# A change to a kernel

A Trainium2 kernel in Tile for eight cores. Each change is traced through the code before it is run; then its result is given, and at the end why.

## The inputs

From the reference program:

~~~python
D_MODEL = 1024
BATCH = 1
SEQ = 512
DEPTH = 2
ROPE_THETA = 10000.0
NORM_EPS = 1e-6
Q_BLOCK = 128
NEG_INF = -1e30
N_BRANCHES = 3
DIFF_HEADS = 4
DIFF_HEAD_DIM = 64
DIFF_V_DIM = 2 * DIFF_HEAD_DIM
DIFF_WIDTH = DIFF_HEADS * DIFF_V_DIM
DIL_PATTERNS = ((128, 1), (512, 4), (2048, 16))
DIL_HEADS = 4
DIL_HEAD_DIM = 64
DIL_WIDTH = DIL_HEADS * DIL_HEAD_DIM
MLA_HEADS = 8
MLA_NOPE_DIM = 64
MLA_ROPE_DIM = 32
MLA_V_DIM = 64
MLA_Q_LORA = 768
MLA_KV_LORA = 256
MLA_WIDTH = MLA_HEADS * MLA_V_DIM
MLP_HIDDEN = 4 * D_MODEL
IN_COLS = (2 * DIFF_HEADS * 2 * DIFF_HEAD_DIM + DIFF_WIDTH
           + len(DIL_PATTERNS) * 3 * DIL_HEADS * DIL_HEAD_DIM
           + MLA_Q_LORA + MLA_KV_LORA + MLA_ROPE_DIM
           + N_BRANCHES * D_MODEL)
kernel_name = "hybrid_gated_diff_dilated_mla_encoder"
_drawn_inputs = setup_float32
def setup_float32(seed: int = 0) -> dict:
    key = jax.random.key(0)
    ks = jax.random.split(key, 20)
    def nrm(k, shape, fan_in):
        return jax.random.normal(k, shape, jnp.float32) * (fan_in ** -0.5)
    def gain(k, shape):
        return 1.0 + 0.05 * jax.random.normal(k, shape, jnp.float32)
    return {
        "x": jax.random.normal(ks[0], (BATCH, SEQ, D_MODEL), jnp.float32),
        "w_in": nrm(ks[1], (DEPTH, D_MODEL, IN_COLS), D_MODEL),
        "b_gate": 0.01 * jax.random.normal(ks[2], (DEPTH, N_BRANCHES, D_MODEL), jnp.float32),
        "g_mix": gain(ks[3], (DEPTH, D_MODEL)),
        "diff_lambda": 0.1 * jax.random.normal(ks[4], (DEPTH, 4, DIFF_HEAD_DIM), jnp.float32),
        "g_diff": gain(ks[5], (DEPTH, DIFF_V_DIM)),
        "g_cq": gain(ks[6], (DEPTH, MLA_Q_LORA)),
        "g_ckv": gain(ks[7], (DEPTH, MLA_KV_LORA)),
        "w_uq": nrm(ks[8], (DEPTH, MLA_Q_LORA, MLA_HEADS * (MLA_NOPE_DIM + MLA_ROPE_DIM)), MLA_Q_LORA),
        "w_ukv": nrm(ks[9], (DEPTH, MLA_KV_LORA, MLA_HEADS * (MLA_NOPE_DIM + MLA_V_DIM)), MLA_KV_LORA),
        "w_o_diff": nrm(ks[10], (DEPTH, DIFF_WIDTH, D_MODEL), DIFF_WIDTH),
        "w_o_dil": nrm(ks[11], (DEPTH, DIL_WIDTH, D_MODEL), DIL_WIDTH),
        "w_o_mla": nrm(ks[12], (DEPTH, MLA_WIDTH, D_MODEL), MLA_WIDTH),
        "w_out": nrm(ks[13], (DEPTH, D_MODEL, D_MODEL), D_MODEL),
        "g_mlp": gain(ks[14], (DEPTH, D_MODEL)),
        "w_up": nrm(ks[15], (DEPTH, D_MODEL, MLP_HIDDEN), D_MODEL),
        "w_down": nrm(ks[16], (DEPTH, MLP_HIDDEN, D_MODEL), MLP_HIDDEN),
        "g_final": gain(ks[17], (D_MODEL,)),
    }
def setup_float32(seed=0):
    import zlib
    import numpy as np
    out = dict(_drawn_inputs(seed))
    spreads = {}
    factors = {'b_gate': 8.0, 'g_cq': 8.0, 'g_ckv': 8.0}
    for name, (base, spread) in spreads.items():
        noise = np.random.default_rng([zlib.crc32(name.encode()), seed]).standard_normal(out[name].shape)
        drawn = base * np.exp(spread * noise) if base else spread * noise
        out[name] = jnp.asarray(drawn.astype(out[name].dtype))
    for name, factor in factors.items():
        out[name] = (out[name] * factor).astype(out[name].dtype)
    return out
def setup_inputs():
    return {k: jnp.asarray(v).astype(jnp.bfloat16) for k, v in setup_float32(0).items()}
~~~

## The kernel

This version passes the check below. Parts that the changes do not touch are left out, as marked.

~~~python
import math
import ml_dtypes
import numpy as np
import concourse.bass as bass
from concourse import mybir
BF = mybir.dt.bfloat16
F32 = mybir.dt.float32
FH = mybir.dt.float16
I32 = mybir.dt.int32
ALU = mybir.AluOpType
AF = mybir.ActivationFunctionType
AX = mybir.AxisListType
# ... lines 13 to 21 left out
def _tables():
# ... lines 23 to 29 left out
    own = np.array([[4 * n + 2 * hf + c for c in range(2) for n in range(128)] for hf in range(2)])
    a = f64[None, :, None] * own[:, None, :]
    t["ropeo"] = np.stack([np.cos(a), np.sin(a)], 2).astype(np.float16)
    t["ropeq"] = (0.125 * np.stack([np.cos(a), np.sin(a)], 2)).astype(np.float16)
# ... lines 34 to 64 left out
def kernel(tc, ins, outs):
# ... lines 66 to 78 left out
    ):
        pe_half = nc.tensor.partition_id() % 2
        OWN = nc.tensor.snap(pe_half * 32)
# ... lines 82 to 211 left out
        def load_tables():
# ... lines 213 to 215 left out
            ropeq = cT["ropeq"] = cp.tile([128, 2, 256], FH, name="ropeq")
            dma(ropeq[:], tabs["ropeq"][bass.ds(half, 1)].rearrange("o p a n -> p (o a) n"))
# ... lines 218 to 220 left out
            ropeqk = cT["ropeqk"] = cp.tile([128, 2, 256], FH, name="ropeqk")
            dma(ropeqk[0:64], tabs["ropeq"][bass.ds(half, 1), 0:64].rearrange("o p a n -> p (o a) n"))
            dma(ropeqk[64:128], tabs["ropeo"][bass.ds(half, 1), 64:128].rearrange("o p a n -> p (o a) n"))
# ... lines 224 to 233 left out
        g0 = cp.tile([128, 16], F32, name="g0")
        gv = cp.tile([128, 40], F32, name="gv")
        def first_vector():
            gp = ps("rp", BF)
            nc.tensor.transpose(gp[:, 0:16], vec0[:], idb[0:16, 0:16])
            nc.vector.tensor_copy(g0[:], gp[:, 0:16])
# ... lines 240 to 246 left out
        def late_vectors():
# ... lines 248 to 259 left out
            for l in range(2):
                li = 0.8 - 0.6 * math.exp(-0.3 * l)
                nc.vector.scalar_tensor_tensor(
                    nlam[:, l:l + 1], lexp[:, l, 1:2], -li, lexp[:, l, 0:1], op0=ALU.add, op1=ALU.subtract
# ... lines 264 to 268 left out
        def rsqrt(a, shape, nm):
            y = ap.tile(shape, F32, name="rs_y", tag="rs_y" + nm)
            if shape[-1] <= 4:
                nc.gpsimd.tensor_tensor(y[:], a, mhalf[0:shape[0], 0:shape[1]], op=ALU.pow)
                return y
            t = ap.tile(shape, F32, name="rs_t", tag="rs_t" + nm)
            nc.vector.tensor_scalar(
                y[:].bitcast(I32), a.bitcast(I32), -0.5, MAGIC, op0=ALU.mult, op1=ALU.add
            )
            for _ in range(2):
                nc.vector.tensor_tensor(t[:], y[:], y[:], op=ALU.mult)
                nc.vector.scalar_tensor_tensor(t[:], t[:], -0.5, a, op0=ALU.mult, op1=ALU.mult)
                nc.vector.scalar_tensor_tensor(y[:], t[:], 1.5, y[:], op0=ALU.add, op1=ALU.mult)
            return y
# ... lines 283 to 285 left out
        def sent(cc, n, srcs):
            still.append((cc, n, srcs))
        def settle():
            for cc, n, srcs in still:
                cc.wait_inc(cc.sems[-1], n * nc.gpsimd.remote_dma_broadcast_local_sem_inc, acquire_for_writing=srcs,
                            block_collective=True)
            still.clear()
        def ag_send(cc, tiles, src, q, s0=0):
            return cc.remote_dma_broadcast_einops(
                tiles[q][:], src[:, 2 * q:2 * q + 2, :].rearrange("p b n -> p (b n)"),
                remote_sem=cc.sems[s0 + q], local_sem=cc.sems[-1], repeat="R p f -> S p R f")
        def alltoall(dst, src, stream, n=1):
            with tc.collective(replica_groups=G, shared_outs=[dst], sems=n, stream=stream) as cc:
                inc = cc.remote_dma_broadcast_einops(dst, src, remote_sem=cc.sems[0], rearrange="R p S f -> S p R f")
                cc.wait_inc(cc.sems[0], inc, acquire=[dst])
# ... lines 301 to 304 left out
            return tiles[k // 2][:, :, bass.ds(off + b, 32)].rearrange("p r (c j) -> p c r j", c=2)
        def clear(p_):
            nc.tensor.matmul(p_, onesb[:, 0:p_.shape[0]], zz[:, 0:p_.shape[1]], start=True, stop=False)
        b2 = cp.tile([128, 256], FH, name="b2")
        k2 = cp.tile([128, 256], FH, name="k2")
        k1 = cp.tile([128, 256], FH, name="k1")
        k0 = cp.tile([128, 512], FH, name="k0")
        nc.vector.memset(k0[64:128, :], 0.0)
        nc.vector.memset(b2[64:128, :], 0.0)
        nc.vector.memset(k2[64:128, :], 0.0)
        nc.vector.memset(k1[0:64, :], 0.0)
        osend = ap.tile([128, 8, 64], FH, name="osend")
        nc.vector.memset(osend[64:128], 0.0)
        ptags = ["pj", "sc", "tp"]
        ss = ap.tile([128, 4], F32, name="ss")
        junk = ap.tile([128, 1024], BF, name="junk", tag="fd")
        junk2 = ap.tile([128, 1024], BF, name="junk2", tag="fe")
        wcg = ap.tile([128, 2, 8, 128], BF, name="wcg", tag="mT")
        def turned(diags, dt, dst, scale, qs, engs):
            for q in qs:
                if diags is None:
                    p_ = ps(ptags[q % 3], dt)
                    pv = [p_[:, 0:512], p_[:, 512:1024]]
                else:
                    pv = [ps(ptags[(2 * q + j) % 3], dt)[:] for j in range(2)]
                for j in range(2):
                    b = 2 * q + j
                    for i in range(4):
                        o_ = pv[j][:, i * 128:(i + 1) * 128]
                        i_ = xall[i][:, b * 128:(b + 1) * 128]
                        if diags is None:
                            nc.tensor.transpose(o_, i_, idb[:])
                        else:
                            nc.tensor.matmul(o_, i_, diags[i][:], start=True, stop=True)
                for j in range(2):
                    b = 2 * q + j
                    o_ = hview(dst, b).rearrange("p r (c j) -> p r c j", c=4)
                    i_ = pv[j].rearrange("p (r j c) -> p r c j", r=8, c=4)
                    sc = g0[:, b:b + 1] if scale else 1.0
                    if engs[b] == "A":
                        nc.scalar.activation(o_, i_, AF.Copy, scale=sc)
                    elif scale:
                        nc.vector.tensor_scalar(o_, i_, sc, None, op0=ALU.mult)
                    else:
                        nc.vector.tensor_copy(o_, i_)
        def warm_up(n, tag="o"):
            p_ = ps(tag)
            for _ in range(n):
                nc.tensor.matmul(p_[:], onesb[:], zz[:], start=True, stop=True)
        xT = [ap.tile([128, 8, 128], BF, name="xT", tag=f"ag{q}") for q in range(4)]
        hn0 = ag_tiles("agn")
        dgs = [ap.tile([128, 128], FH, name="xdg", tag=f"xdg{i}") for i in range(4)]
        csend0 = ap.tile([128, 8, 64], F32, name="csend", tag="fa")
        crecv0 = ap.tile([128, 8, 64], F32, name="crecv", tag="fc")
        def first_stage():
            load_vecs()
# ... lines 361 to 377 stand in the diff
            for k in range(8):
                nc.vector.scalar_tensor_tensor(wcg[:, 1, k], W[0]["wc"][:, k], g0[:, k:k + 1], wcg[:, 0, k],
                                               op0=ALU.mult, op1=ALU.subtract)
# ... lines 381 to 387 stand in the diff
                turned(dgs, F32, hn0, True, range(2 * i, 2 * i + 2), "AAVVAAVV")
            alltoall(crecv0[:], csend0[:], "c0", 40)
        with tc.manual_schedule(engines={mybir.EngineType.DVE, mybir.EngineType.Pool}):
            first_stage()
        x = ap.tile([128, 8, 64], F32, name="x", tag="x", bufs=2)
        def own_tokens():
            xp = ps("tp", BF)
            for b in range(8):
                nc.tensor.transpose(xp[:, b * 64:(b + 1) * 64], xrow[:, b * 128:(b + 1) * 128], idb[0:64, 0:64])
            nc.vector.tensor_copy(x[:].rearrange("p b (c j) -> p b c j", c=4),
                                  xp[:, 0:512].rearrange("p (b j c) -> p b c j", b=8, c=4))
            pre.part(0, 8)
            late_vectors()
        R = slice(64, 96)
        def spread(cols, n, rows=False):
            d = ap.tile([64, n, 64], F32, name="spd", tag=f"spd{n}", bufs=2)
            src, dv_ = idb[0:64, 0:64], [d[:, i] for i in range(n)]
            if rows:
                src = src.rearrange("p (j c) -> p c j", c=4)
                dv_ = [v.rearrange("p (c j) -> p c j", c=4) for v in dv_]
            for i in range(n):
                nc.vector.tensor_scalar(dv_[i], src, cols[:, i:i + 1], None, op0=ALU.mult)
            def finish():
                p_ = ps("o")
                nc.tensor.matmul(p_[:, 0:64 * n], onesf[0:64, :], d[:].rearrange("p a b -> p (a b)"), start=True, stop=True)
                return p_[:, 0:64 * n].rearrange("p (a b) -> p a b", a=n)
            return finish
        class Pre:
            def __init__(self, x, gcol, lo):
# ... lines 417 to 423 stand in the diff
                    self.rsn = ap.tile([128, 8, 64], F32, name="rsn")
            def part(self, b0, b1):
                bs = slice(b0, b1)
                g = bc(g0[:, self.gcol + b0:self.gcol + b1], 64)
# ... lines 428 to 437 stand in the diff
            def own_stats(self):
                ms = ap.tile([64, 1], F32, name="ms")
                nc.vector.tensor_scalar(ms[:], self.ssx[:] if self.lo else self.sp[0:64, 0:1], 1.0 / 1024, 1e-6,
                                        op0=ALU.mult, op1=ALU.add)
                rc = rsqrt(ms[:], [64, 1], "a")
                self.em = ap.tile([64, 1], F32, name="em")
                nc.vector.tensor_scalar(self.em[:], ms[:], 1e-6, None, op0=ALU.mult)
                self.rows = spread(rc, 1, self.lo)
            def own_rows(self):
                rp = self.rows()
                if self.lo:
                    self.rs = rp[:, 0, :]
                else:
                    rs = ap.tile([128, 64], F32, name="rs")
                    nc.vector.tensor_copy(rs[:], rp[:, 0, :])
                    self.rs = rs[:]
            def stats(self):
                self.own_rows()
                with tc.collective(replica_groups=G, shared_outs=[self.rsn[:]], sems=1, stream="r") as cc:
                    inc = cc.remote_dma_broadcast_einops(self.rsn[:], self.rs, remote_sem=cc.sems[0], repeat="R p f -> S p R f")
                    cc.wait_inc(cc.sems[0], inc, acquire=[self.rsn[:]])
            def normed(self):
                self.h = h = ap.tile([128, 8, 64], FH, name="h", tag="hn")
                for q in range(2):
                    bs = slice(4 * q, 4 * q + 4)
                    nc.gpsimd.tensor_tensor(h[:, bs], self.hi[:, bs], bcm(self.rs, 4), op=ALU.mult)
                hn = [ap.tile([128, 8, 128], FH, name="agn", tag=f"agn{q}") for q in range(4)]
                with tc.collective(replica_groups=G, shared_outs=[t[:] for t in hn], sems=5, stream="hn") as cc:
                    for q in range(4):
                        inc = ag_send(cc, hn, h, q)
                    for q in range(4):
                        cc.wait_inc(cc.sems[q], inc, acquire=[hn[q][:]])
                sent(cc, 4, [h[:]])
                return hn
            def factors(self):
                rso = ap.tile([128, 2, 8, 16], F32, name="rso")
                nc.scalar.activation(rso[:], self.rsn[:, :, bass.ds(AOWN, 32)].rearrange("p r (c j) -> p c r j", c=2), AF.Copy)
                return self.rsn[:].rearrange("p r n -> p (r n)"), rso[:].rearrange("p c r j -> p (c r j)")
        def mla_c(l, pre, ht):
            w = W[l]
            cps = ps("pj")
            for k in range(8):
                nc.tensor.matmul(cps[:], w["wc"][:, k], hview(ht, k), start=(k == 0), stop=(k == 7))
            csend = ap.tile([128, 8, 64], F32, name="csend", tag="fa")
            nc.scalar.activation(csend[:].rearrange("p b n -> p (b n)"), cps[:], AF.Copy)
            crecv = ap.tile([128, 8, 64], F32, name="crecv", tag="fc")
            alltoall(crecv[:], csend[:], "c1")
            return crecv
        def mla_k(l, pre):
            krp = ps("tp")
            wkr = W[l]["wkr"]
            nc.scalar.activation(wkr[:, :, 32:48], wkr[:, :, 16:32], AF.Copy)
            nc.scalar.activation(wkr[:, :, 48:64], wkr[:, :, 0:16], AF.Copy)
            wkr = W[l]["wkr"]
# ... lines 492 to 497 stand in the diff
            rs = pre.rs
            kt1 = ap.tile([128, 64], F32, name="kt1")
            kt2 = ap.tile([128, 64], F32, name="kt2")
            nc.vector.tensor_tensor(kt1[R], krp[R, 0:64], ropem[R, 0], op=ALU.mult)
            nc.vector.tensor_tensor(kt2[R], krp[96:128, 0:64], ropem[R, 1], op=ALU.mult)
            kr = ap.tile([128, 64], F32, name="kr")
            nc.vector.tensor_tensor(kr[R], kt1[R], kt2[R], op=ALU.add)
            krs = ap.tile([32, 2, 64], FH, name="krs")
            if pre.lo:
                nc.vector.tensor_tensor(kr[R], kr[R], rs[R], op=ALU.mult)
                nc.vector.tensor_copy(krs[:, 0], kr[R])
                krh = ap.tile([128, 64], F32, name="krh")
                nc.vector.tensor_copy(krh[R], krs[:, 0])
                nc.vector.tensor_tensor(krs[:, 1], kr[R], krh[R], op=ALU.subtract)
            else:
                nc.vector.tensor_tensor(krs[:, 0], kr[R], rs[R], op=ALU.mult)
            return krs
        def mla_sq(l, crecv):
            prec = l == 0
            c3 = crecv[:]
            csq = ap.tile([128, 8, 64], F32 if prec else BF, name="csq", tag="fd" if prec else "sq")
            nc.scalar.activation(csq[:], c3, AF.Square)
            go_after(crecv[0:1, 0, 0:1], "A", lambda: load[l]("wo"))
            wuq = W[l]["wuq"]
            nc.scalar.activation(wuq[:, :, 96:112], wuq[:, :, 80:96], AF.Copy)
            nc.scalar.activation(wuq[:, :, 112:128], wuq[:, :, 64:80], AF.Copy)
            cg = ap.tile([128, 8, 64], F32, name="cg", tag="fa")
            nc.vector.tensor_tensor(cg[:], c3, bc(gv[:, 24 + 8 * l:32 + 8 * l], 64), op=ALU.mult)
            return csq, cg
        def mla_norm(l, csq, cg, em):
            prec = l == 0
            sp = ps("o")
            on = onesf[:, 0:1] if prec else onec[:]
            if prec:
                css = ap.tile([128, 2, 64], F32, name="css")
                nc.vector.reduce_sum(css[:, 0], csq[:, 0:6].rearrange("p b n -> p n b"), axis=AX.X)
                nc.vector.reduce_sum(css[:, 1], csq[:, 6:8].rearrange("p b n -> p n b"), axis=AX.X)
                for i in range(2):
                    nc.tensor.matmul(sp[0:64, i:i + 1], css[:, i], on, start=True, stop=True)
            else:
                for b in range(8):
                    i = b // 6
                    nc.tensor.matmul(sp[0:64, i:i + 1], csq[:, b], on, start=(b in (0, 6)), stop=(b in (5, 7)))
            mc = ap.tile([64, 2], F32, name="msc")
            nc.vector.scalar_tensor_tensor(mc[:, 0:1], sp[0:64, 0:1], 1.0 / 768, em[:], op0=ALU.mult, op1=ALU.add)
            nc.vector.scalar_tensor_tensor(mc[:, 1:2], sp[0:64, 1:2], 1.0 / 256, em[:], op0=ALU.mult, op1=ALU.add)
            return spread(rsqrt(mc[:], [64, 2], "c"), 2)
        def mla_norm2(l, rows, cg):
            prec = l == 0
            rs = rows()
            ch = ap.tile([128, 8, 64], FH, name="ch", tag="ch")
            tgt = ap.tile([128, 8, 64], F32, name="cf", tag="fb") if prec else ch
            nc.vector.tensor_tensor(tgt[:, 6:8], cg[:, 6:8], bcm(rs[:, 1], 2), op=ALU.mult)
            nc.vector.tensor_tensor(tgt[:, 0:6], cg[:, 0:6], bcm(rs[:, 0], 6), op=ALU.mult)
            terms, tiles = [ch], [ag_tiles()]
            if prec:
                cl = ap.tile([128, 8, 64], FH, name="cl", tag="lo")
                nc.vector.tensor_copy(ch[:], tgt[:])
                nc.vector.tensor_tensor(cl[:], tgt[:], ch[:], op=ALU.subtract)
                terms.append(cl)
                tiles.append(ag_tiles("al"))
            return terms, tiles
        def mla_send(l, terms, tiles, krs):
            nr = 64 * len(terms)
            krr = ap.tile([32, 8, 128], FH, name="krr", tag="krr")
# ... lines 563 to 573 stand in the diff
            sent(cc, len(flat) + 1, [t[:] for t in terms] + [krs[:]])
            return krv
        def mla_qkv(l, tiles, krv):
            w = W[l]
            prec = l == 0
            wuq = w["wuq"]
            nt = 2 if prec else 1
            mq = ap.tile([128, 2, 512], FH, name="mq")
            kc = ap.tile([128, 2, 512], FH, name="kc")
            mvx = ap.tile([128, 512], FH, name="mvx")
            for i in range(nt):
                nc.gpsimd.tensor_copy(kc[R, i].rearrange("p (r n) -> p r n", r=8), krv[:, :, i * 64:(i + 1) * 64])
            go_after(krv[0:1, 0, 0:1], "P", lambda: load[l]("second"))
            kvp = ps("pj")
            for i in range(2 * nt):
                nc.tensor.matmul(kvp[:], w["wkv"][:, i % 2], hview(tiles[i // 2], 6 + i % 2), start=(i == 0), stop=(i == 2 * nt - 1))
            nc.scalar.activation(kc[0:64, 0], kvp[0:64], AF.Copy)
            nc.scalar.activation(mvx[64:128], kvp[64:128], AF.Copy)
            qp = ps("pj")
            for i in range(6 * nt):
                nc.tensor.matmul(qp[:], wuq[:, i % 6], hview(tiles[i // 6], i % 6), start=(i == 0), stop=(i == 6 * nt - 1))
            sc = 96.0 ** -0.5
            nc.scalar.activation(mq[0:64, 0], qp[0:64], AF.Copy, scale=sc)
            qt1 = ap.tile([128, 512], F32, name="qt1", tag="fc")
            qt2 = ap.tile([128, 512], F32, name="qt2", tag="fe")
            nc.vector.tensor_tensor(qt1[R], qp[R], ropemq[R, 0], op=ALU.mult)
            nc.vector.tensor_tensor(qt2[R], qp[96:128], ropemq[R, 1], op=ALU.mult)
            if prec:
                qf = ap.tile([128, 512], F32, name="qf", tag="fb")
                nc.vector.tensor_tensor(qf[R], qt1[R], qt2[R], op=ALU.add)
                nc.vector.tensor_tensor(kc[0:64, 1], kvp[0:64], kc[0:64, 0], op=ALU.subtract)
                nc.vector.scalar_tensor_tensor(mq[0:64, 1], qp[0:64], sc, mq[0:64, 0], op0=ALU.mult, op1=ALU.subtract)
                nc.gpsimd.tensor_copy(mq[R, 0], qf[R])
                nc.gpsimd.tensor_tensor(mq[R, 1], qf[R], mq[R, 0], op=ALU.subtract)
            else:
                nc.vector.tensor_tensor(mq[R, 0], qt1[R], qt2[R], op=ALU.add)
            return mq, kc, mvx
        def scaled(pp, nt, rsv):
            xs = ap.tile([128, 512], FH, name="rp_x", bufs=5)
            nc.vector.tensor_tensor(xs[:, 0:nt], pp[:, 0:nt], rsv, op=ALU.mult)
            return xs
        def plain(pp, nt):
            xs = ap.tile([128, 512], FH, name="rp_x", bufs=5)
            nc.scalar.activation(xs[:, 0:nt], pp[:, 0:nt], AF.Copy)
            return xs
        def pre_rot(xs, nt, ctab, stab, np_=128):
            t1 = ap.tile([128, 512], FH, name="rp_1", tag="rp_1", bufs=3)
            t2 = ap.tile([128, 512], FH, name="rp_2", bufs=3)
            nc.gpsimd.tensor_tensor(t1[0:np_, 0:nt], xs[0:np_, 0:nt], ctab, op=ALU.mult)
            nc.vector.tensor_tensor(t2[0:np_, 0:nt], xs[0:np_, 0:nt], stab, op=ALU.mult)
            return t1, t2
        def rot(t12, nt, outs_, np_=128, tag="rp"):
            t1, t2 = t12
            rp = ps(tag)
            nc.tensor.matmul(rp[0:np_, 0:nt], cT["idh"][0:np_, 0:np_], t1[0:np_, 0:nt], start=True, stop=False)
            nc.tensor.matmul(rp[0:np_, 0:nt], cT["perm"][0:np_, 0:np_], t2[0:np_, 0:nt], start=False, stop=True)
            for dst, rows in outs_:
                nc.scalar.activation(dst, rp[rows, 0:nt], AF.Copy)
        def layer(l, x, pre, ht):
# ... lines 633 to 637 left out
            perm, idh, ropen, ropeq, ropek0, ropeqk, mask0, mask12 = (
                cT[k][:] for k in ("perm", "idh", "ropen", "ropeq", "ropek0", "ropeqk", "mask0", "mask12"))
            wl = w["wl"]
            os4 = osend[:].rearrange("p s (a c j) -> p s a c j", a=2, c=2)
            def proj(cols, rhs_fn, n, m=128, tag="pj"):
                p_ = ps(tag)
                for k in range(8):
                    nc.tensor.matmul(p_[0:m, 0:n], cols(k), rhs_fn(k), start=(k == 0), stop=(k == 7))
                return p_
            def pair(i):
                return lambda k: wl[:, k, i:i + 2, :].rearrange("p a d -> p (a d)")
            own = lambda k: hcls(hn, k, OWN)
# ... lines 650 to 652 left out
            dk = ap.tile([128, 512], FH, name="dk")
            dq = ap.tile([128, 256], FH, name="dq")
            b1 = ap.tile([128, 256], FH, name="b1")
# ... lines 656 to 670 left out
            def softmax(sps, pb):
                nms = []
                for s_, n in sps:
                    m_ = small("nm")
                    nc.vector.reduce_max(m_[:], s_, axis=AX.X, negate=True)
                    nms.append(m_)
# ... lines 677 to 681 left out
                for s_, n in sps:
# ... lines 683 to 685 left out
                    ls.append(li)
                return ls
            def diag(ls, neg=False):
                lr = ls[0]
                if len(ls) == 2:
                    lr = small("lr")
                    nc.vector.tensor_tensor(lr[:], ls[0][:], ls[1][:], op=ALU.add)
# ... lines 693 to 720 left out
            def s_diff(qt):
                for sub in range(2):
                    rows = slice(64 * sub, 64 * sub + 64)
                    sp = ps("sc")
                    nc.tensor.matmul(sp[:], dq[rows, qt * 128:(qt + 1) * 128], dk[rows, :], start=True, stop=True)
# ... lines 726 to 735 left out
                at = ap.tile([128, 4, 128], FH, name="at", bufs=2)
                transposed([a[0], b[0]], st["Dd", qt], range(4), at[:], "A" if qt else "V")
                st["at", qt] = at
            def v_diff(qt):
                if qt == 0:
                    st["op"] = ps("o")
                    st["ss"] = small("ss", 2)
# ... lines 743 to 746 left out
                nc.scalar.activation(osq[:], op[:, qt * 128:(qt + 1) * 128], AF.Square, accum_out=st["ss"][:, qt:qt + 1])
            def n_diff():
                msd = small("msd", 2)
                nc.vector.tensor_scalar(msd[:], st["ss"][:], 1.0 / 128, 1e-6, op0=ALU.mult, op1=ALU.add)
                st["rd"] = rsqrt(msd[:], [128, 2], "d")
# ... lines 752 to 762 left out
            def s_dil(c2):
                qs = slice(c2 * 128, (c2 + 1) * 128)
                s0, s1 = ps("sc"), ps("sc")
                nc.tensor.matmul(s0[:], b1[:, qs], k0[:], start=True, stop=False)
                nc.tensor.matmul(s0[:], idb[:], mask0[:, c2], start=False, stop=True)
                nc.tensor.matmul(s1[:, 0:128], b1[:, qs], k1[:, qs], start=True, stop=False)
# ... lines 769 to 789 left out
                for kt in range(4):
                    nc.tensor.transpose(vt[:, kt * 64:(kt + 1) * 64], mvx[64:128, kt * 128:(kt + 1) * 128],
                                        idh[64:128, 64:128])
                mv = st["mv"] = ap.tile([128, 4, 64], FH, name="mv")
                nc.vector.tensor_copy(mv[:].rearrange("p a b -> p (a b)"), vt[:, 0:256])
            def s_mla(qt):
                sp = ps("pj")
                pairs = [(0, 0)] if l == 1 else [(0, 0), (1, 0), (0, 1)]
                for i, (a_, b_) in enumerate(pairs):
                    nc.tensor.matmul(sp[:], mq[0:96, a_, qt * 128:(qt + 1) * 128], kc[0:96, b_],
                                     start=(i == 0), stop=(i == len(pairs) - 1))
                pb = ap.tile([128, 512], FH, name="pb", tag="pb", bufs=4)
                st["M", qt] = (pb, softmax([(sp[:], 512)], pb))
            def t_mla(qt):
                transposed([st["M", qt][0]], st["Md", qt], range(4), mT[:, :, qt, :], "AVAV"[qt])
            def v_mla(qt):
                if qt == 0:
                    st["om"] = ps("o")
                om = st["om"]
                qs = slice(qt * 128, (qt + 1) * 128)
                for kt in range(4):
                    nc.tensor.matmul(om[0:64, qs], st["mv"][:, kt], mT[:, kt, qt, :], start=(kt == 0), stop=(kt == 3))
                if qt == 3:
                    nc.vector.tensor_copy(omsend[:, 0:4, :].rearrange("p a b -> p (a b)"), om[0:64, 0:256])
                    nc.scalar.activation(omsend[:, 4:8, :].rearrange("p a b -> p (a b)"), om[0:64, 256:512], AF.Copy)
            gs = {"n": 0}
            def fill(n):
                for _ in range(n):
                    i, k = divmod(gs["n"], 8)
                    if k == 0:
                        gs["p"] = ps("rp")
                    nc.tensor.matmul(gs["p"][:], w["wg"][:, i, k], hview(hn, k), start=(k == 0), stop=(k == 7))
                    if k == 7:
                        nc.scalar.activation(gsend[:, :, i, :], gs["p"][:].rearrange("p (s n) -> p s n", s=8), AF.Tanh,
                                             bias=hb[:, 3 * l + i:3 * l + i + 1], scale=0.5)
                    gs["n"] += 1
            if l == 0:
                other_vectors()
            crecv = crecv0 if l == 0 else mla_c(l, pre, ht)
            if l == 1:
                pre.stats()
                hn = pre.normed()
                rsn, rso = pre.factors()
            pp = proj(lambda k: w["wd"][:, 1, k], lambda k: hview(hd, k), 512)
            x_dk = plain(pp, 512) if l == 0 else scaled(pp, 512, rsn)
            pp = proj(lambda k: w["wd"][:, 0, k], lambda k: hcls(hd, k, OWN), 256, tag="sc")
            x_dq = plain(pp, 256) if l == 0 else scaled(pp, 256, rso)
            if l == 0:
                jk = ap.tile([64, 1024], BF, name="jk", tag="fd")
                pre.ssx = ap.tile([64, 1], F32, name="ssx")
                nc.scalar.activation(jk[:], xrow[:], AF.Square, accum_out=pre.ssx[:])
                pre.own_stats()
            pp = proj(lambda k: w["wd"][:, 2, k], lambda k: hview(hd, k), 512, tag="sc")
            t_dk = pre_rot(x_dk, 512, ropen[:, 0], ropen[:, 1])
            t_dq = pre_rot(x_dq, 256, ropeq[:, 0], ropeq[:, 1])
            vx = plain(pp, 512) if l == 0 else scaled(pp, 512, rsn)
            if l == 0:
# ... lines 847 to 870 stand in the diff
            pp = ps("pj")
            for i, fn in enumerate((own, oth)):
                for k in range(8):
                    nc.tensor.matmul(pp[:, i * 256:(i + 1) * 256], pair(6)(k), fn(k), start=(k == 0), stop=(k == 7))
                if i == 0:
                    rot(t_b2, 256, [(b2[0:64], slice(0, 64)), (k1[64:128], slice(64, 128))])
                    rot(t_k2, 256, [(k2[0:64], slice(0, 64))], np_=64, tag="tp")
                    s_diff(0)
            x0v = plain(pp, 512)
            t_k0 = pre_rot(x0v, 512, ropek0[:, 0], ropek0[:, 1], np_=64)
            pp = proj(lambda k: wl[:, k, 8], own, 256, m=64)
            x1v = ap.tile([64, 256], FH, name="x1v")
            nc.scalar.activation(x1v[:], pp[0:64, 0:256], AF.Copy)
            d_diff(0)
            fill(4)
            t_diff(0)
            s_diff(1)
            fill(4)
            d_diff(1)
            rot(t_k0, 512, [(k0[0:64, :], slice(0, 64))], np_=64, tag="tp")
            mq, kc, mvx = mla_qkv(l, mtiles, krv)
            vp, vp1 = ps("tp", FH), ps("tp", FH)
            for i in range(8):
                if i < 4:
                    src, rows = x0v[64:128, i * 128:(i + 1) * 128], slice(64, 128)
                elif i < 6:
                    src, rows = x2v[64:128, (i - 4) * 128:(i - 3) * 128], slice(64, 128)
                else:
                    src, rows = x1v[:, (i - 6) * 128:(i - 5) * 128], slice(0, 64)
                nc.tensor.transpose((vp1 if i >= 6 else vp)[:, i * 64:(i + 1) * 64], src, idh[rows, rows])
            for t_, a_, b_ in ((vp, 0, 6), (vp1, 6, 8)):
                nc.scalar.activation(lv[:, a_:b_].rearrange("p a d -> p (a d)"), t_[:, a_ * 64:b_ * 64], AF.Copy)
            with tc.manual_schedule(engines={mybir.EngineType.DVE}):
                v_diff(0)
                t_diff(1)
                s_dil(0)
                if l == 0:
                    fill(8)
                s_mla(0)
                s_mla(1)
                if l == 1:
                    fill(8)
                v_diff(1)
                d_dil(0)
                n_diff()
                s_dil(1)
                t_dil(0)
                d_mla(0)
                d_mla(1)
                n_diff2()
                s_mla(2)
                s_mla(3)
                vt_mla()
                fill(4)
                t_mla(0)
                t_mla(1)
                d_dil(1)
# ... lines 928 to 944 left out
            for e in range(2):
                er = slice(64 * e, 64 * e + 64)
# ... lines 947 to 952 left out
            for b in range(8):
                cb = slice(b * 128, (b + 1) * 128)
                nb_ = slice(b * 64, (b + 1) * 64)
                for hh in range(4):
                    nc.tensor.matmul(y0[:, nb_], w["woa"][:, hh, cb], orv[:, hh, :, 0, :], start=(hh == 0), stop=(hh == 3))
            for b in range(8):
                cb = slice(b * 128, (b + 1) * 128)
                nb_ = slice(b * 64, (b + 1) * 64)
# ... lines 961 to 970 left out
            nc.vector.scalar_tensor_tensor(m0[:], g4[:, :, 0, :], 1.0, v3(y0), op0=ALU.add, op1=ALU.mult)
            nc.vector.scalar_tensor_tensor(m1[:], g4[:, :, 1, :], 1.0, v3(y1), op0=ALU.add, op1=ALU.mult)
            nc.vector.tensor_tensor(m0[:], m0[:], m1[:], op=ALU.add)
# ... lines 974 to 977 left out
            for b in range(8):
                cb = slice(b * 128, (b + 1) * 128)
# ... lines 980 to 983 left out
            sq2 = ap.tile([128, 8, 64], BF, name="sq2", tag="sq")
# ... lines 985 to 987 left out
            with tc.manual_schedule(engines={mybir.EngineType.DVE}):
                for i in range(2):
                    bs = slice(4 * i, 4 * i + 4)
                    nc.vector.scalar_tensor_tensor(m2[:, bs], g4[:, bs, 2, :], 1.0, h3(y2[i]), op0=ALU.add, op1=ALU.mult)
                    nc.vector.tensor_tensor(mg[:, bs], m0[:, bs], m2[:, bs], op=ALU.add)
# ... lines 993 to 999 left out
                for i in range(2):
                    for j in range(2):
                        bs = slice(4 * i + 2 * j, 4 * i + 2 * j + 2)
                        nc.vector.scalar_tensor_tensor(x2[:, bs], h3(xo[i])[:, 2 * j:2 * j + 2], 0.5, x[:, bs],
                                                       op0=ALU.mult, op1=ALU.add)
                    for j in range(2):
                        q = 2 * i + j
                        bs = slice(2 * q, 2 * q + 2)
                        nc.vector.tensor_tensor(h2[:, bs], x2[:, bs], bc(gv[:, 8 * l + 2 * q:8 * l + 2 * q + 2], 64), op=ALU.mult)
            h2t = ag_tiles()
            with tc.collective(replica_groups=G, shared_outs=[t[:] for t in h2t], sems=5, stream="h2") as cc:
                for q in range(4):
                    inc = ag_send(cc, h2t, h2, q)
                for q in range(4):
                    cc.wait_inc(cc.sems[q], inc, acquire=[h2t[q][:]])
# ... lines 1015 to 1032 left out
            nc.vector.tensor_scalar(r2[:], sp2[:, 0:64], 1.0 / 1024, 1e-6, op0=ALU.mult, op1=ALU.add)
# ... lines 1034 to 1048 left out
            with tc.collective(replica_groups=G, shared_outs=[t[:] for t in recvs], sems=5, stream="p") as cc:
                for q in range(4):
# ... lines 1051 to 1057 left out
                    inc = cc.remote_dma_broadcast_einops(
                        recvs[q][:], sends[q][:].rearrange("p s b n -> p s (b n)"), remote_sem=cc.sems[q],
                        local_sem=cc.sems[-1], rearrange="R p S f -> S p R f")
                for q in range(4):
                    cc.wait_inc(cc.sems[q], inc, acquire=[recvs[q][:]])
            sent(cc, 4, [t[:] for t in sends])
            t3 = ap.tile([128, 8, 64], F32, name="t3", tag="fb")
            def total(q):
                bs = slice(2 * q, 2 * q + 2)
# ... lines 1067 to 1070 left out
                nc.vector.tensor_tensor(x3[:, bs], t3[:, bs], x2[:, bs], op=ALU.add)
            if l == 1:
                return x3, total
            pre = Pre(x3, 8, False)
            ht = ag_tiles()
            with tc.collective(replica_groups=G, shared_outs=[t[:] for t in ht], sems=5, stream="h") as cc:
                for q in range(4):
                    total(q)
                    pre.part(2 * q, 2 * q + 2)
                    inc = ag_send(cc, ht, pre.hi, q)
                    if q:
                        pre.sums(2 * q - 2, 2 * q)
                pre.sums(6, 8)
                for q in range(4):
                    cc.wait_inc(cc.sems[q], inc, acquire=[ht[q][:]])
            pre.own_stats()
            settle()
            sent(cc, 4, [pre.hi[:]])
            return x3, pre, ht
        pre = Pre(x, 0, True)
        x, pre, ht = layer(0, x, pre, xT)
        x, total = layer(1, x, pre, ht)
        hf = ap.tile([128, 8, 64], FH, name="hf", tag="hsend")
        sq = ap.tile([128, 8, 64], BF, name="sqx", tag="sq")
        st = ps("o")
        fp_ = [ps("pj", FH), ps("sc", FH)]
        def turn(q):
            for b in range(2 * q, 2 * q + 2):
                nc.tensor.transpose(fp_[b // 4][0:64, (b % 4) * 128:(b % 4 + 1) * 128], hf[:, b], cT["idh"][:])
                nc.tensor.matmul(st[0:64, 0:1], sq[:, b], onec[:], start=(b == 0), stop=(b == 7))
        for q in range(4):
            bs = slice(2 * q, 2 * q + 2)
# ... lines 1103 to 1106 left out
            nc.scalar.activation(sq[:, bs].rearrange("p b (j c) -> p b c j", c=4),
# ... lines 1108 to 1112 left out
        nc.vector.tensor_scalar(ms[:], st[0:64, 0:1], 1.0 / 1024, 1e-6, op0=ALU.mult, op1=ALU.add)
        rs = rsqrt(ms[:], [64, 1], "f")
# ... lines 1115 to 1120 left out
        with tc.collective(replica_groups=G, shared_outs=fr, sems=NF, stream="f") as cc:
            for i in range(NF):
                cs = slice(i * wf, (i + 1) * wf)
# ... lines 1124 to 1127 left out
                inc = cc.remote_dma_broadcast_einops(fr[i], fsend[:, cs], remote_sem=cc.sems[i], repeat="R p f -> S p R f")
            for i in range(NF):
                cc.wait_inc(cc.sems[i], inc, acquire=[fr[i]])
# ... lines 1131 to 1134 left out
~~~

## The check

Each version is built for the chip and then run in the instruction-level simulator with its race detector on. The run must end, and the outputs must be finite and agree with the reference within bounds. A version can fail by a data race, a semaphore race, a deadlock, NaN or inf, wrong values, a read of memory that it has not written, or a refusal by the build. The simulator fills memory that was never written with NaN and refuses most reads of bytes that still belong to an earlier tile. Tile gives a tile its slot at its first write; tiles of one tag take their slots in the order in which the code first writes them, while other ready work may be reordered; a deadlock over slots is found when the kernel is built.

## Change 1, to the kernel above

~~~diff
--- before.py
+++ after.py
@@ -361,17 +361,21 @@
             warm_up(8)
             first_vector()
             rst = []
+            def row_factors(i):
+                mst = ap.tile([128, 2], F32, name=f"mst{i}")
+                nc.vector.tensor_scalar(mst[:], ss[:, 2 * i:2 * i + 2], 1.0 / 1024, 1e-6, op0=ALU.mult, op1=ALU.add)
+                rst.append(rsqrt(mst[:], [128, 2], f"t{i}"))
             for i in range(4):
                 if i % 2 == 0:
                     nc.scalar.activation(junk[:], xall[i][:], AF.Square, accum_out=ss[:, i:i + 1])
                 else:
                     nc.vector.tensor_tensor_reduce(junk2[:], xall[i][:], xall[i][:], 1.0, 0.0, ALU.mult, ALU.add, ss[:, i:i + 1])
-                    mst = ap.tile([128, 2], F32, name=f"mst{i}")
-                    nc.vector.tensor_scalar(mst[:], ss[:, i - 1:i + 1], 1.0 / 1024, 1e-6, op0=ALU.mult, op1=ALU.add)
-                    rst.append(rsqrt(mst[:], [128, 2], f"t{i}"))
+                if i == 1:
+                    row_factors(0)
             turned(None, BF, xT, False, range(4), "AAVVAAVV")
-            for k in range(0, 8, 2):
+            for k in (0, 4, 2, 6):
                 nc.gpsimd.tensor_tensor(wcg[:, 0, k:k + 2], W[0]["wc"][:, k:k + 2], bc(g0[:, k:k + 2], 128), op=ALU.mult)
+            row_factors(1)
             load_vecs2()
             for i in range(4):
                 nc.vector.tensor_scalar(dgs[i][:], idh_c[:], rst[i // 2][:, i % 2:i % 2 + 1], None, op0=ALU.mult)
@@ -381,7 +385,7 @@
             warm_up(3)
             cps = ps("rp")
             for i in range(2):
-                for k in range(8):
+                for k in (0, 1, 4, 5, 2, 3, 6, 7):
                     nc.tensor.matmul(cps[:], wcg[:, i, k], hview(xT, k), start=(i == 0 and k == 0), stop=(i == 1 and k == 7))
                 if i == 1:
                     nc.vector.tensor_copy(csend0[:].rearrange("p b n -> p (b n)"), cps[:])
@@ -417,7 +421,7 @@
                 self.x, self.gcol, self.lo = x, gcol, lo
                 self.hi = ap.tile([128, 8, 64], FH, name="hi", tag="hsend")
                 if lo:
-                    self.lw = ap.tile([128, 8, 64], FH, name="lw", tag="lo")
+                    self.lw = ap.tile([128, 8, 64], FH, name="lw", tag="sq")
                 else:
                     self.sq = ap.tile([128, 8, 64], BF, name="sq", tag="sq")
                     self.sp = ps("o")
@@ -428,10 +432,10 @@
                 nc.vector.tensor_tensor(self.hi[:, bs], self.x[:, bs], g, op=ALU.mult)
                 if not self.lo:
                     nc.scalar.activation(self.sq[:, bs], self.x[:, bs], AF.Square)
-                else:
-                    for b in range(b0, b1):
-                        nc.vector.scalar_tensor_tensor(self.lw[:, b], self.x[:, b], g0[:, self.gcol + b:self.gcol + b + 1],
-                                                       self.hi[:, b], op0=ALU.mult, op1=ALU.subtract)
+            def low(self, b0, b1):
+                for b in range(b0, b1):
+                    nc.vector.scalar_tensor_tensor(self.lw[:, b], self.x[:, b], g0[:, self.gcol + b:self.gcol + b + 1],
+                                                   self.hi[:, b], op0=ALU.mult, op1=ALU.subtract)
             def sums(self, b0, b1):
                 for b in range(b0, b1):
                     nc.tensor.matmul(self.sp[0:64, 0:1], self.sq[:, b], onec[:], start=(b == 0), stop=(b == 7))
@@ -492,6 +496,7 @@
             terms = [pre.hi, pre.lw] if pre.lo else [pre.hi]
             n = 8 * len(terms)
             if l == 0:
+                pre.low(0, 8)
                 pre.own_rows()
             for i in range(n):
                 nc.tensor.matmul(krp[64:128, 0:64], wkr[:, i % 8], terms[i // 8][:, i % 8], start=(i == 0), stop=(i == n - 1))
@@ -563,11 +568,11 @@
             krv = krr[:].rearrange("p r f -> p (r f)")[:, 0:8 * nr].rearrange("p (r f) -> p r f", r=8)
             flat = [t for ts in tiles for t in ts]
             with tc.collective(replica_groups=G, shared_outs=[t[:] for t in flat] + [krv], sems=len(flat) + 2, stream="m") as cc:
-                cc.remote_dma_broadcast_einops(krv, krs[:].rearrange("p a n -> p (a n)")[:, 0:nr], remote_sem=cc.sems[len(flat)],
-                                               local_sem=cc.sems[-1], repeat="R p f -> S p R f")
                 for i, tt in enumerate(terms):
                     for q in (3, 0, 1, 2):
                         inc = ag_send(cc, tiles[i], tt, q, 4 * i)
+                cc.remote_dma_broadcast_einops(krv, krs[:].rearrange("p a n -> p (a n)")[:, 0:nr], remote_sem=cc.sems[len(flat)],
+                                               local_sem=cc.sems[-1], repeat="R p f -> S p R f")
                 for i, t in enumerate(flat):
                     cc.wait_inc(cc.sems[i], inc, acquire=[t[:]])
                 cc.wait_inc(cc.sems[len(flat)], inc, acquire=[krv])
@@ -847,24 +852,24 @@
                 own_tokens()
             pp = proj(pair(0), own, 256)
             x_b1 = plain(pp, 256)
-            krs = mla_k(l, pre)
             if l == 1:
                 go_after(hn[3][0:1, 0, 0:1], "A", lambda: load[1]("wg"))
+            rot(t_dk, 512, [(dk[:], slice(0, 128))])
+            t_b1 = pre_rot(x_b1, 256, ropeq[:, 0], ropeq[:, 1])
+            pp = proj(pair(2), own, 256)
+            x_b2 = plain(pp, 256)
             csq, cg = mla_sq(l, crecv)
-            rot(t_dk, 512, [(dk[:], slice(0, 128))])
             rows = mla_norm(l, csq, cg, pre.em)
+            t_b2 = pre_rot(x_b2, 256, ropeqk[:, 0], ropeqk[:, 1])
+            pp = proj(pair(4), own, 256)
+            x2v = plain(pp, 256)
             rot(t_dq, 256, [(dq[:], slice(0, 128))], tag="tp")
             vps = ps("tp", FH)
             for kt in range(4):
                 nc.tensor.transpose(vps[:, kt * 128:(kt + 1) * 128], vx[:, kt * 128:(kt + 1) * 128], idh[:])
             nc.scalar.activation(dv[:].rearrange("p a b -> p (a b)"), vps[:, 0:512], AF.Copy)
-            t_b1 = pre_rot(x_b1, 256, ropeq[:, 0], ropeq[:, 1])
-            pp = proj(pair(2), own, 256)
             terms, mtiles = mla_norm2(l, rows, cg)
-            x_b2 = plain(pp, 256)
-            t_b2 = pre_rot(x_b2, 256, ropeqk[:, 0], ropeqk[:, 1])
-            pp = proj(pair(4), own, 256)
-            x2v = plain(pp, 256)
+            krs = mla_k(l, pre)
             t_k2 = pre_rot(x2v, 256, ropek0[:, 0, 0:256], ropek0[:, 1, 0:256], np_=64)
             krv = mla_send(l, terms, mtiles, krs)
             rot(t_b1, 256, [(b1[:], slice(0, 128))], tag="tp")
~~~

### Trace

**Step 1. Hunks in order.**
- First stage: the row-factor code becomes `row_factors(i)`, called with 0 at `i == 1` and with 1 after the `wcg` products. Tiles `mst0`/`mst1`, tags `rs_yt0`/`rs_yt1`. The `wcg` order becomes 0, 4, 2, 6.
- `cps` matmuls: k order 0,1,4,5,2,3,6,7 in one `rp` bank.
- `lw`: tag `lo` becomes `sq`.
- `part` loses the low-part loop, which becomes `low`.
- `mla_k`: calls `pre.low(0, 8)` for layer 0, on DVE.
- `mla_send`: the `krs` broadcast moves behind the `ag_send` calls; semaphores `cc.sems[len(flat)]` and `cc.sems[-1]`.
- `layer`: `mla_k` moves behind `mla_norm2`; two projections and the `pre_rot` of t_b1 and t_b2 move forward; `rot(t_dk)` moves ahead of `mla_sq`. Tags `pj`, `tp`, `rp`, `o`, `rp_x`, `rp_1`, `rp_2`.

**Step 2. Row factors.** Does each factor read written sums? `row_factors(0)` reads `ss[:, 0:2]`, written by the ACT square at i=0 and the DVE reduce at i=1, both earlier in the code. `row_factors(1)` reads `ss[:, 2:4]`, written at i=2 and i=3. `rst` gets two entries before the `dgs` loop, which reads `rst[0]` for i=0,1 and `rst[1]` for i=2,3, columns 0 and 1. The old slice `ss[:, i - 1:i + 1]` at i=1,3 names the same columns. The helper's shape [128, 2] takes the `pow` branch of `rsqrt`, both operands and result being SBUF, which GpSimd may access.

**Step 3. Can the manual DVE and Pool orders block each other?** DVE order is `mst0`, the reduce at i=3, its copies in `turned`, `mst1`, `dgs`, then the `wcg[:, 1, k]` writes. Pool order is pow(0), products k=0,4,2,6, pow(1). Pool's products need `g0` from `first_vector`, ahead of all of this. pow(1) needs `mst1`, which precedes `dgs` on DVE; `dgs[0]` and `dgs[1]` need only pow(0), and `dgs[2]` needs pow(1). The DVE writes of `wcg[:, 1, k]` need Pool products that precede pow(1). No edge runs from a Pool instruction to a DVE one behind its consumer. If `mst` shares one slot, the second write waits only for pow(0), already earlier on Pool. No cycle.

**Step 4. Accumulation flags with the new k order.** The first trip is i=0, k=0, where `start=(i == 0 and k == 0)` is true. A middle trip, i=0, k=4, has neither flag. The last is i=1, k=7, where stop is true. So the opening matmul clears the written bits of the bank, and fifteen others add. The Trainium skill's PSUM page says the first matmul of a group must carry that clear, and the rest accumulate where the bit is set; k=0 is still first in the tuple. Pairs (0,1), (4,5), (2,3), (6,7) match the Pool order, and all 8 k are present in each pass. `turned` between the passes uses `pj`, `sc`, `tp` banks, not `cps`'s `rp` bank.

**Step 5. Who writes `hi` and `lw` before `mla_k` reads them?** `own_tokens` writes `x`, then `pre.part(0, 8)` writes all eight blocks of `hi`; it runs before `proj(pair(0), own, 256)`. `pre.low(0, 8)` then writes `lw[:, 0]` through `lw[:, 7]` from `x`, `g0` and `hi`, all SBUF, before the matmuls over `terms[i // 8][:, i % 8]`, i = 0..15. In layer 1 `pre.lo` is False, `terms` holds only `hi`, and `low` is not called. The later `part` calls at the layer end had `lo` False and lose nothing.

**Step 6. The `sq` and `lo` tags.** `cl` is now first written before `lw`. Had both kept `lo`, `lw` would have had to wait for `cl`, whose slot is held by a pending send. With `sq` the printed order is: `lw`, `sq2`, the second `Pre.sq`, layer 1's `csq`, `sq2`, `sqx`. In layer 0 `csq` uses `fd`, so it does not intervene. `lw`'s last reader is the `krp` matmul at i=15, long before `sq2`. Sizes match: 8·64·2 = 1024 bytes for FH and BF alike. `lo` now holds only `cl`.

**Step 7. PSUM tag `o`, assuming even a single slot.** The order in layer 0 is now: `sp` of `mla_norm` (read by the two `mc` writes), the factors of `mla_norm2` (read by the two `tgt` products), then `own_rows` (read by `kr[R]` times `rs[R]`). Each tile's readers stand before the next tile's first write. `pre.rs` in PSUM stays live only inside `mla_k`. Each DVE operation has one PSUM input: `kt1` and `kt2` take `krp`, and the `kr` product takes `rs`. In layer 1 `own_rows` was run in `stats`, and `rs` is an SBUF tile.

**Step 8. `spd` slots.** The `spd1` tile from `own_stats` waits longer for its matmul, but `mla_norm` uses `spd2`. The next `spd1` is written at the layer end, after `own_rows`. `em` is read by `mla_norm`, which follows `pre.own_stats()` in both layers.

**Step 9. `rp_1`/`rp_2`, three slots.** Layer 0 writes t_dk, t_dq, t_b1 as 1, 2, 3. The fourth, t_b2, needs t_dk's slot; `rot(t_dk, ...)` stands before it. The fifth, t_k2, needs t_dq's slot; `rot(t_dq, ...)` precedes it. The sixth, t_k0, needs t_b1's, freed by the `rot(t_b1, ...)` right after `mla_send`. At most three are live at once.

**Step 10. `rp_x`, five slots.** x_dk, x_dq, vx, x_b1, x_b2 fill five. x2v is sixth and takes x_dk's slot, whose readers are in the earlier `pre_rot`. x0v is seventh and takes x_dq's, also consumed. Nothing waits for a reader that follows in the code.

**Step 11. `tp` and `pj`.** `krp` is first written after `rot(t_dq, ...)` and `vps`, whose ACT copies precede it; `kt1` and `kt2` read it before `rot(t_b1, ...)`. Each moved `pj` projection is drained by `plain` at once.

**Step 12. The send order.** Does a later `krs` broadcast upset a count? It keeps its own `cc.sems[len(flat)]`, distinct from `sems[0..len(flat)-1]` of the tiles, and the local semaphore still collects `len(flat) + 1` sends. That is 8+1 = 9 in layer 0 and 4+1 = 5 in layer 1, with 10 and 6 semaphores. `inc` was already the one returned by `ag_send`. The part of `krs` that is sent, columns `0:nr`, is written by `mla_k`, called ahead of `mla_send`, and `sent` still guards `krs` and the terms. All cores issue the same order.

**Step 13. `fa`, `fc`, `fb`, and the weight loads.** `cg` in `fa` is read by `mla_norm2`; `crecv` in `fc` is read by `mla_sq`, before `qt1`. `cf` in `fb` is consumed before `qf`. `go_after(..., load[l]("wo"))` and the layer 1 `"wg"` load now precede `mla_k`'s ACT copies into `wkr`. Would they take `wkr`'s slot? The weight pool's tags are in left-out lines, so the printed code does not decide it.

**Step 14. Weighing.** No printed line shows a fault. The riskiest new access is `lw` in the `sq` slot, and it is closed by its last read in `krp`'s matmuls ahead of `sq2`. The `rp_1` count is closed by `rot(t_dk, ...)` before t_b2. The weight-slot question of step 13 remains as residual doubt, which would show as a deadlock. The forecast is that the version passes.

Verdict before the run: it passes the check (chance of passing: 86 in 100).

### Result

The version passed the check.

## Why change 1 passed

A near version deadlocked:

~~~text
concourse.bass_interp.DeadlockException: Deadlock detected!
Tile precv_1408 (needed by I-1413, InstRemoteDMABroadcastHostgenTriggerAnt from kernel.py::1054) is waiting for a slot of tag 'agn0' of pool 'act' (bufs=1); all of that tag's slots are held by agn_217.
Tile precv_1409 (needed by I-1413, InstRemoteDMABroadcastHostgenTriggerAnt from kernel.py::1054) is waiting for a slot of tag 'agn1' of pool 'act' (bufs=1); all of that tag's slots are held by agn_218.
Tile precv_1410 (needed by I-1413, InstRemoteDMABroadcastHostgenTriggerAnt from kernel.py::1054) is waiting for a slot of tag 'agn2' of pool 'act' (bufs=1); all of that tag's slots are held by agn_219.
[cut]
~~~

From that version to this one:

~~~diff
--- before.py
+++ after.py
@@ -422,5 +422,5 @@
                 self.hi = ap.tile([128, 8, 64], FH, name="hi", tag="hsend")
                 if lo:
-                    self.lw = ap.tile([128, 8, 64], FH, name="lw", tag="lo")
+                    self.lw = ap.tile([128, 8, 64], FH, name="lw", tag="sq")
                 else:
                     self.sq = ap.tile([128, 8, 64], BF, name="sq", tag="sq")
~~~

The risky place is `lw`'s slot. Change 1 moves `krs = mla_k(l, pre)` behind `mla_norm2` and puts `pre.low(0, 8)` inside `mla_k`, so in layer 0 `cl`, tag `lo`, is first written before `lw`. In the kernel before the change `lw` came first in `lo` and was finished with in `mla_k`.

`cl` is a send source. `sent(cc, len(flat) + 1, [t[:] for t in terms] + [krs[:]])` records it for the count of all nine sends, the one of `krs` among them, and `settle` declares the wait. With `acquire_for_writing=srcs` later writes of those bytes wait for that count, and with `block_collective=True` the wait runs on Pool. But `krs` needs `kr`, which needs `krp`, whose last eight matmuls read `lw`. With one `lo` slot, `lw` waits for `cl`, `cl` for the `krs` send, and that send for `lw`.

`tag="sq"` breaks the circle: `lw` comes first there in the printed lines, and its last reader is a `krp` matmul, before `sq2`.

The near version differs only in that tag and deadlocked. Its message names `precv` tiles waiting for `agn0` to `agn2`, which are held by `agn_217` to `agn_219`; this is likely downstream of the blocked `krp` matmuls in layer 0. `lw` and `cl` are not in the printed part; one slot for `lo` is read from `bufs=1` printed for pool 'act' and from both tiles passing no `bufs=`.

On a chip. No chip run of this version is shown, and a pass in the simulator leaves that open.

The trace in hindsight. The decider was step 6: "`lw` would have had to wait for `cl`, whose slot is held by a pending send". The near run agrees with it. The step leaves out why that slot cannot come free first: the wait covers 8 + 1 = 9 sends, and the ninth is `krs`, which needs `lw`.



The counts recompute: 16 matmuls with one start, 9 and 5 sends with 10 and 6 semaphores, three `rp_1` slots and five `rp_x` slots. Step 13 rested on left-out weight tags and step 2 on the unprinted `mhalf`. The pass settles step 13's doubt for the simulator: the moved loads cause no deadlock.

To carry over. When a tile's first write moves behind that of another tile of its tag, check whether the earlier one is a send source whose release counts a send that depends on the later tile.
